# A change to a kernel

A Trainium2 kernel in raw Bass. Each change is traced through the code before it is run; then its result is given, and at the end why.

## The inputs

From the reference program:

~~~python
D_MODEL = 1024
BATCH = 1
SEQ = 1024
DEPTH = 1
DEC_BATCH = 8
DEC_SEQ = 1
PAST_LEN = 256
PAGE_SIZE = 128
N_META = 16
N_HEADS_A = 4
DH_QK = 64
DV_A = 2 * DH_QK
W_A = N_HEADS_A * DV_A
QK_W = N_HEADS_A * 2 * DH_QK
W_C = D_MODEL - W_A
CONV_WIDTH = 3
D_MIX = W_A + W_C
D_PROJ = 2 * QK_W + W_A + 3 * W_C
SPLITS = [QK_W, 2 * QK_W, 2 * QK_W + W_A, 2 * QK_W + W_A + W_C, 2 * QK_W + W_A + 2 * W_C]
N_BUCKETS = 32
MAX_EXACT = N_BUCKETS // 2
MAX_DISTANCE = 128
N_GROUPS = 4
EXPERTS_PER_GROUP = 8
N_EXPERTS = N_GROUPS * EXPERTS_PER_GROUP
TOP_K = 2
D_FF = 256
Q_BLOCK = 128
EPS = 1e-5
NEG_INF = -1e30
ATTN_SCALE = DH_QK ** -0.5
kernel_name = "hymba_diffattn_shortconv_hiermoe_step"
_drawn_inputs = setup_inputs
def setup_inputs(seed: int = 0) -> dict:
    key = jax.random.key(seed)
    ks = jax.random.split(key, 32)
    f32 = jnp.float32
    n_pages = PAST_LEN // PAGE_SIZE
    n_pool = (DEC_BATCH * n_pages * 5) // 4
    nrm = lambda kk, shape, scale=1.0: jax.random.normal(kk, shape, f32) * scale
    gain = lambda kk, shape: 1.0 + 0.02 * jax.random.normal(kk, shape, f32)
    page_table = jax.random.permutation(ks[5], n_pool)[:DEC_BATCH * n_pages]
    page_table = page_table.reshape(DEC_BATCH, n_pages).astype(jnp.int32)
    return {
        "x_prompt": nrm(ks[0], (BATCH, SEQ, D_MODEL)),
        "x_sample": nrm(ks[1], (DEC_BATCH, DEC_SEQ, D_MODEL)),
        "cache_k": nrm(ks[2], (DEPTH, n_pool, PAGE_SIZE, N_HEADS_A, 2, DH_QK)),
        "cache_v": nrm(ks[3], (DEPTH, n_pool, PAGE_SIZE, N_HEADS_A, DV_A)),
        "state_conv": nrm(ks[4], (DEPTH, DEC_BATCH, CONV_WIDTH - 1, W_C)),
        "page_table": page_table,
        "meta_tokens": nrm(ks[6], (N_META, D_MODEL)),
        "rel_bias": nrm(ks[7], (N_BUCKETS, N_HEADS_A), 0.5),
        "w_in": nrm(ks[8], (DEPTH, D_MODEL, D_PROJ), D_MODEL ** -0.5),
        "w_out": nrm(ks[9], (DEPTH, D_MIX, D_MODEL), D_MIX ** -0.5),
        "norm_attn": gain(ks[10], (DEPTH, D_MODEL)),
        "norm_ffn": gain(ks[11], (DEPTH, D_MODEL)),
        "lambda_q1": nrm(ks[12], (DEPTH, DH_QK), 0.1),
        "lambda_k1": nrm(ks[13], (DEPTH, DH_QK), 0.1),
        "lambda_q2": nrm(ks[14], (DEPTH, DH_QK), 0.1),
        "lambda_k2": nrm(ks[15], (DEPTH, DH_QK), 0.1),
        "attn_subln": gain(ks[16], (DEPTH, DV_A)),
        "conv_w": nrm(ks[17], (DEPTH, CONV_WIDTH, W_C), CONV_WIDTH ** -0.5),
        "conv_norm": gain(ks[18], (DEPTH, W_C)),
        "router_group": nrm(ks[19], (DEPTH, D_MODEL, N_GROUPS), D_MODEL ** -0.5),
        "router_expert": nrm(ks[20], (DEPTH, D_MODEL, N_EXPERTS), D_MODEL ** -0.5),
        "w_gate": nrm(ks[21], (DEPTH, N_EXPERTS, D_MODEL, D_FF), D_MODEL ** -0.5),
        "w_up": nrm(ks[22], (DEPTH, N_EXPERTS, D_MODEL, D_FF), D_MODEL ** -0.5),
        "w_down": nrm(ks[23], (DEPTH, N_EXPERTS, D_FF, D_MODEL), D_FF ** -0.5),
        "norm_final": gain(ks[24], (D_MODEL,)),
    }
def setup_inputs(seed=0):
    import zlib
    import numpy as np
    out = dict(_drawn_inputs(seed))
    spreads = {}
    factors = {'attn_subln': 3.165,
     'norm_final': 8.15,
     'norm_ffn': 3.5,
     'lambda_q2': 5.648,
     'conv_norm': 5.926}
    for name, (base, spread) in spreads.items():
        noise = np.random.default_rng([zlib.crc32(name.encode()), seed]).standard_normal(out[name].shape)
        drawn = base * np.exp(spread * noise) if base else spread * noise
        out[name] = __import__('jax').numpy.asarray(drawn.astype(out[name].dtype))
    for name, factor in factors.items():
        out[name] = (out[name] * factor).astype(out[name].dtype)
    return out
~~~

## The kernel

This version passes the check below. Parts that the changes do not touch are left out, as marked.

~~~python
from contextlib import ExitStack
import math
import numpy as np
import concourse.bass as bass
from concourse import mybir
F32 = mybir.dt.float32
F32R = mybir.dt.float32r
I32 = mybir.dt.int32
ALU = mybir.AluOpType
ACT = mybir.ActivationFunctionType
AX = mybir.AxisListType
P = 128
D = 1024
SEQ, META, DEC = 1024, 16, 8
TOK = META + SEQ + DEC
PROMPT = META + SEQ
NT = -(-TOK // P)
ROWS = [min(P, TOK - P * i) for i in range(NT)]
# ... lines 19 to 26 left out
NE, NG, EPG = 32, 4, 8
# ... lines 28 to 35 left out
CB = 96
OV = -(-TOK // CB) - 1
XB = 22
# ... lines 39 to 44 stand in the diff
    nf = np.maximum(n, 16).astype(np.float32)
    log_b = 16 + (np.log(nf / np.float32(16)) / np.float32(math.log(8.0)) * np.float32(16)).astype(np.int32)
    return np.where(n < 16, n, np.minimum(log_b, 31))
def constants():
    cols, at = [], {}
    def put(name, a):
        a = np.broadcast_to(np.asarray(a, np.float32), (P, np.shape(a)[-1]))
        at[name] = (sum(c.shape[1] for c in cols), a.shape[1])
        cols.append(a)
    r = np.arange(P)
    put("ident", np.eye(P))
    put("mhalf", np.full(NT * 4, -0.5))
    put("flip", np.eye(P)[::-1])
    put("before", (r[:, None] < r[None, :]).astype(np.float32))
    put("ones", np.ones(P))
    put("iota128", r)
    row = r[:, None] + P * np.arange(NT)[None, :]
# ... lines 62 to 68 stand in the diff
    put("pair", (r[:, None] // 2 == np.arange(32)[None, :]).astype(np.float32))
    put("quad", (r[:, None] % 4 == np.arange(4)[None, :]).astype(np.float32))
    put("eps", [EPS])
    table = np.concatenate(cols, 1)
    dist = (STRIP - 1) - np.arange(GW)
    hot = np.zeros((NE + 1, GW), np.float32)
    hot[np.where(dist >= 0, t5_bucket(np.maximum(dist, 0)), NE), np.arange(GW)] = 1.0
    return table, at, hot
def step_kernel(nc, I, O):
# ... lines 78 to 85 left out
    h_dram = dram("residual", (TOK, D))
    hn_dram = dram("normed", (TOK, D))
    y_dram = dram("expert_rows", (CB * MAXB, D))
    ctx = ExitStack()
    with ctx:
        cursor = [nc.sbuf_base + (-nc.sbuf_base) % 64]
        def at(name, shape, dt, offset):
            return nc.alloc_sbuf_tensor_at(name, shape, dt, offset=offset)
# ... lines 94 to 107 left out
        def C(name, rows=P):
            a, n = CAT[name]
            return cst[0:rows, a:a + n]
# ... lines 111 to 122 left out
        logits = keep("logits", [P, NT, NG + NE])
# ... lines 124 to 128 left out
        UB = 5
        ust = keep("ust", [P, UB, 20])
        hst = keep("hst", [P, 2, 4])
        gate_w = keep("gate_w", [P, 2, NT])
        addr = keep("addr", [P, 2 * NT], I32)
# ... lines 134 to 141 left out
        rks = keep("rks", [P, 3, 2, NT])
        gs = keep("gs", [P, 6, NT])
        r0 = region(200192)
# ... lines 145 to 153 left out
        r_sc = r0 + 127488
        r_at = r0 + 144128
        r_on = r0 + 148736
        r_o = r0 + 149760
# ... lines 158 to 207 left out
        pj = [bank(f"pj{i}") for i in range(6)]
# ... lines 209 to 216 left out
        def cols(i):
            return slice(P * i, P * i + ROWS[i])
# ... lines 219 to 222 left out
            def did(ins):
                ins.then_inc(s, 1)
                n[0] = n[0] + 1
                return n[0]
# ... lines 227 to 229 left out
        s_fill = sem("s_fill")
# ... lines 231 to 234 left out
        s_zero = sem("s_zero")
        s_lam = sem("s_lam")
        s_lexp = sem("s_lexp")
        s_ssq = sem("s_ssq")
        s_pool = sem("s_pool")
        s_step = sem("s_step")
        s_rstd = sem("s_rstd")
        s_xn = sem("s_xn")
# ... lines 243 to 245 left out
        s_bias = sem("s_bias")
# ... lines 247 to 289 left out
        s_lge = sem("s_lge")
        s_dconst = sem("s_dconst")
# ... lines 292 to 428 left out
        def store_rows(sp, kind, h):
# ... lines 430 to 432 left out
            part = slice(P * h, P * (h + 1))
# ... lines 434 to 453 left out
        def store_tile(sp, i):
            M = ROWS[i]
            sp.wait_ge(s_hx, 2 * i + 2)
            sp.dma_start(h_dram[cols(i)], h_sb[0:M, i % 2, :]).then_inc(s_hst[i % 2], 16)
            sp.wait_ge(s_hn, i + 1)
            sp.dma_start(hn_dram[cols(i)], hn[0:M, i % 2, :]).then_inc(s_hnst[i % 2], 16)
        def load_page(sp, n):
            b = n // PAGES
            if n == 0:
                sp.dma_start(pages_sb[:], I["page_table"].rearrange("(o b) n -> o (b n)", o=1)).then_inc(s_pt, 16)
# ... lines 464 to 470 left out
            if n % PAGES == 0:
                if n >= 4:
                    sp.wait_ge(s_pair, n - 2)
                sp.dma_start(q_all[:, b % 2, :], bass.AP(tensor=qs_dram.tensor, offset=QKW * b, ap=[[0, P], [1, QKW]])).then_inc(s_qall[b % 2], 16)
            sp.dma_start(k_page[:, n % KR, :], kp_rows[bass.ds(page, 1)].rearrange("a s c -> (a s) c")).then_inc(s_k4[b % 2], 16)
        def load_values(sp, b):
            for n in (PAGES * b, PAGES * b + 1):
# ... lines 478 to 480 left out
                sp.dma_start(v_page[n % 4][:], vp_rows[bass.ds(page, 1)].rearrange("a s c -> (a s) c")).then_inc(s_v4[b % 2], 16)
# ... lines 482 to 491 left out
        def sync_ad(sp):
            load_x(sp, 0)
            sp.dma_start(cst[:, 0:NFIRST], c_table[:, 0:NFIRST]).then_inc(s_first, 16)
            sp.dma_start(g_in[:], bass.AP(tensor=I["norm_attn"].tensor, offset=0, ap=[[0, P], [1, D]])).then_inc(s_const, 16)
# ... lines 496 to 512 left out
            for s in range(SLOTS):
# ... lines 514 to 520 left out
                        if FINAL[w_last_user(n)] == g:
                            load_w(sp, n)
                if (h := head_at(s, 6)) is not None and h + 1 < H:
# ... lines 524 to 533 stand in the diff
                    for n in range(KR):
                        load_page(sp, n)
                for n in range(KR, DEC * PAGES):
                    if PAGE_SLOT[n - KR] == s:
                        load_page(sp, n)
                if s == 30:
                    load_wo(sp, 0)
                    sp.wait_ge(s_ch, FINAL[NB - 2] + 1)
                    sp.dma_start(g_ffn[:], bass.AP(tensor=I["norm_ffn"].tensor, offset=0, ap=[[0, P], [1, D]])).then_inc(s_dconst, 16)
                    load_xr(sp, 0)
                if s == 32:
                    for m in range(2, 8):
                        load_wo(sp, m)
                    sp.dma_start(router[:, :, 0:NG], I["router_group"][0].rearrange("(k p) c -> p k c", p=P)).then_inc(s_dconst, 16)
                    sp.dma_start(router[:, :, NG:NG + NE], I["router_expert"][0].rearrange("(k p) c -> p k c", p=P)).then_inc(s_dconst, 16)
# ... lines 549 to 551 left out
                    sp.dma_start(O["conv_sample"][0, :, 0], I["state_conv"][0, :, 1]).then_inc(s_cout, 16)
# ... lines 553 to 578 left out
        def low_w(eng, n):
            eng.wait_ge(s_whi, n + 1)
            w = w_slot(n)
            eng.tensor_tensor(w_lo[w][:], w_raw[w][:], w_hi[w][:].bitcast(F32), ALU.subtract).then_inc(s_wlo, 1)
        def dve_low_wo(dve, m):
            hi, lo = (wc_hi, wc_lo) if m < 4 else (wa_hi, wa_lo)
            dve.wait_ge(s_whi, NB + m + 1)
            dve.tensor_tensor(lo[:, m % 4, :], wo_raw[m][:], hi[:, m % 4, :].bitcast(F32), ALU.subtract).then_inc(s_wol, 1)
        def pool_root(pool, did, t):
# ... lines 588 to 591 left out
            pool.wait_ge(s_pool, did.n[0])
            did(pool.tensor_scalar(ust[0:M, x, 17:18], ust[0:M, x, 16:17], 1.0 / P, EPS, ALU.mult, ALU.add))
            pool.wait_ge(s_pool, did.n[0])
            did(pool.tensor_tensor(ust[0:M, x, 18:19], ust[0:M, x, 17:18], C("mhalf", M)[:, 0:1], ALU.pow))
            pool.wait_ge(s_pool, did.n[0])
# ... lines 597 to 656 left out
        def act_evac(act, g):
# ... lines 658 to 661 left out
            part = slice(t0, t0 + tn)
# ... lines 663 to 706 left out
        def act_ad(act):
# ... lines 708 to 747 left out
            for s in range(SLOTS):
# ... lines 749 to 802 left out
                if s < NU:
# ... lines 804 to 806 left out
                    for c in range(2):
                        act.activation(sc[s % SB][0:M, c, 0:keys(i)], sc[s % SB][0:M, c, 0:keys(i)], ACT.Exp, bias=ust[0:M, s % UB, 8 + c:9 + c],
                                       accum_out=ust[0:M, s % UB, 10 + c:11 + c]).then_inc(s_exp, 1)
# ... lines 810 to 953 left out
        def pe_ad(pe):
            pe.wait_ge(s_first, 16)
            ident = C("ident")
# ... lines 957 to 1118 left out
        def dve_scores(dve, did, s):
# ... lines 1120 to 1127 left out
            for p, (k0, kn) in enumerate(key_pieces(i)):
                m0 = P * (NT - 1) - P * i + k0
                for c in range(2):
                    u = PIE[s] + 2 * p + c
                    dve.wait_ge(s_sc, u + 1)
                    dve.tensor_tensor_reduce(out=sc[s % SB][0:M, c, k0:k0 + kn], in0=pj[2 + c][0:M, 0:kn], in1=strip[0:M, m0:m0 + kn],
                                             scale=1.0, scalar=-3.0e38, op0=ALU.add, op1=ALU.max,
                                             accum_out=ust[0:M, x, 3 * c + p:3 * c + p + 1]).then_inc(s_sb, 1)
# ... lines 1136 to 1146 left out
        def dve_ad(dve, did):
# ... lines 1148 to 1175 left out
            for m in range(2):
                dve.tensor_tensor_reduce(out=lj[:], in0=lq[:, 2 * m, :], in1=lq[:, 2 * m + 1, :], scale=1.0, scalar=0.0,
                                         op0=ALU.mult, op1=ALU.add, accum_out=lamw[:, m:m + 1]).then_inc(s_lam, 1)
                dve.wait_ge(s_lam, m + 1)
            dve.wait_ge(s_lexp, 1)
            dve.scalar_tensor_tensor(lamw[:, 4:5], lamw[:, 3:4], -LAM_INIT, lamw[:, 2:3], ALU.add, ALU.subtract).then_inc(s_lam, 1)
            dve.wait_ge(s_lam, 3)
            dve.wait_ge(s_bias, 3)
            for s in range(SLOTS):
# ... lines 1185 to 1204 left out
                if (i := tile_at(s, L_T)) is not None:
# ... lines 1206 to 1210 left out
                    for b in range(2):
                        part = slice(512 * b, 512 * (b + 1))
                        dve.scalar_tensor_tensor(xr[i % 2][0:M, part], pj[b][0:M, :], crstd[0:M, i:i + 1], xr[i % 2][0:M, part],
                                                 ALU.mult, ALU.add).then_inc(s_t, 1)
                if (i := tile_at(s, L_H)) is not None:
# ... lines 1216 to 1223 left out
                    for b in range(2):
                        part = slice(512 * b, 512 * (b + 1))
                        dve.tensor_tensor(h_sb[0:M, i % 2, part], pj[2 + b][0:M, :], xr[i % 2][0:M, part], ALU.add).then_inc(s_hx, 1)
# ... lines 1227 to 1229 left out
                    if i == 0:
                        dve.wait_ge(s_dconst, 48)
# ... lines 1232 to 1241 left out
                    dve_sample_weights(dve, did)
                if s == S_OUT + 1:
                    dve_sample_last(dve)
# ... lines 1245 to 1253 stand in the diff
                    route_top2(dve, did, 5, TE)
        NS = DEC * H * 2
        k_page = at("k_page", [P, KR, QKW], F32, r_p[0])
# ... lines 1257 to 1276 left out
        s_k4 = [sem("s_k4_0"), sem("s_k4_1")]
        s_v4 = [sem("s_v4_0"), sem("s_v4_1")]
# ... lines 1279 to 1295 left out
        def dve_page(dve, did, n):
            b, g = n // PAGES, n % PAGES
            dve.wait_ge(s_k4[b % 2], 32 * (b // 2 + 1))
# ... lines 1299 to 1303 left out
        def pe_sample(pe, s):
# ... lines 1305 to 1310 left out
            elif s == S_WEIGHTS:
# ... lines 1312 to 1314 left out
                pe.matmul(smp[0:DEC * H, 256:257], C("pair", NS), p64[:, PAST:PAST + 1], start=True, stop=True).then_inc(s_smp, 1)
            elif s != S_OUT:
                pe.wait_ge(s_ak, 1)
                for b in (2 * (s - S_VALUES), 2 * (s - S_VALUES) + 1):
                    pe.wait_ge(s_v4[b % 2], 32 * (b // 2 + 1))
# ... lines 1320 to 1323 left out
        def dve_sample(dve, did, s):
# ... lines 1325 to 1352 left out
            elif s == S_OUT:
# ... lines 1354 to 1357 left out
                dve.tensor_tensor_reduce(out=v32[:], in0=o32[:], in1=o32[:], scale=1.0, scalar=0.0, op0=ALU.mult, op1=ALU.add,
                                         accum_out=st32[:, 1:2]).then_inc(s_q32, 1)
# ... lines 1360 to 1378 left out
        RD = 4
# ... lines 1380 to 1396 left out
        ev = at("ev", [P, 2, NT], F32, r_on + 544)
        xlf = at("xlf", [P, XB + 1], F32, r_on + 640)
# ... lines 1399 to 1409 left out
        xl = at("xl", [P, XB // 2, NE], F32, r0 + 81472)
# ... lines 1411 to 1434 left out
        s_slots = sem("s_slots")
# ... lines 1436 to 1441 left out
        def over_rows(ap, outer, n):
            return spread(ap, [[0, outer], [1, n]])
        def route_top2(dve, did, t0, t1):
            def do(ins):
                did(ins)
                dve.wait_ge(s_step, did.n[0])
            T = t1 - t0
            dve.wait_ge(s_lge, t1)
# ... lines 1450 to 1461 left out
            dve.tensor_tensor(grp[:, 1, t0:t1], g, each(gs[:, 0, t0:t1], T, NG), ALU.subtract).then_inc(s_rx, 1)
            do(dve.tensor_tensor(eq[:, t0:t1], over_rows(C("codeg"), T, NE), each(gs[:, 1, t0:t1], T, NE), ALU.not_equal))
# ... lines 1464 to 1469 left out
            if t1 == NT:
                do(dve.tensor_tensor(eq[:, t0:t1], hot2[:, 0, t0:t1], hot2[:, 1, t0:t1], ALU.add))
                dve.tensor_tensor(mark[:, 1 + t0:1 + t1, :], eq[:, t0:t1], each(C("valid")[:, t0:t1], T, NE), ALU.mult).then_inc(s_mark, 1)
            else:
                dve.tensor_tensor(mark[:, 1 + t0:1 + t1, :], hot2[:, 0, t0:t1], hot2[:, 1, t0:t1], ALU.add).then_inc(s_mark, 1)
            dve.tensor_tensor(gs[:, 2, t0:t1], ms[:, 1, t0:t1], ms[:, 0, t0:t1], ALU.subtract).then_inc(s_rx, 1)
# ... lines 1476 to 1488 left out
        def route_place(dve, did, t0, t1):
            T = t1 - t0
            dve.wait_ge(s_step, did.n[0])
            for c in range(2):
                dve.tensor_tensor(place_hot[:, c, t0:t1], over_rows(C("iota128"), T, CB), each(rk0[:, c, t0:t1], T, CB), ALU.is_equal).then_inc(s_ph, 1)
        def dve_r(dve, did):
            def do(ins):
                did(ins)
                dve.wait_ge(s_step, did.n[0])
# ... lines 1498 to 1505 left out
            dve.sem_inc(s_slots, 1)
        def route_more(dve, did, n, counted=s_step):
            def do(ins):
                did(ins)
                dve.wait_ge(counted, did.n[0])
            nx = [nxs[:, i, NE:2 * NE] for i in range(2)]
            upto, below = nx_ps[:, NE:2 * NE], nx_ps[:, NE - 1:2 * NE - 1]
# ... lines 1513 to 1518 stand in the diff
                do(dve.tensor_tensor(over_e[:], spread(cnt, [[1, NE], [0, OV]]), over_rows(C("over"), NE, OV), ALU.is_gt))
                do(dve.tensor_reduce(nx[0], over_e[:], AX.X, ALU.add))
            elif n == 1:
                for i, d in enumerate((1, 2, 4, 8, 16)):
# ... lines 1523 to 1543 left out
            elif n in (7, 9, 11):
                if n > 7:
                    dve.wait_ge(s_pm, n - 6)
                for j in (n - 7, n - 6):
                    c, t0 = j // 3, 3 * (j % 3)
                    if j >= 2:
                        dve.wait_ge(s_pm, j)
# ... lines 1551 to 1565 stand in the diff
            elif n == 12:
                dve.wait_ge(s_pm, 7)
                do(dve.tensor_scalar(slot_x[0:CB, :], list_x, 0.0, 4096.0, ALU.is_equal, ALU.mult))
                do(dve.scalar_tensor_tensor(slot_x[0:CB, :], list_x, -1.0, slot_x[0:CB, :], ALU.add, ALU.add))
                do(dve.tensor_copy(slot_tok[0:CB, NE:MAXB], slot_x[0:CB, :]))
                dve.sem_inc(s_slots, 1)
        def gates(dve, did):
            def do(ins):
                did(ins)
                dve.wait_ge(s_step, did.n[0])
            dve.wait_ge(s_re, 4)
# ... lines 1577 to 1584 stand in the diff
            act.activation(onesR[:], C("ones"), ACT.Copy).then_inc(s_re, 1)
        def act_gates(act):
            act.wait_ge(s_rx, 6)
            act.activation(grp[:, 2], grp[:, 1], ACT.Exp).then_inc(s_re, 1)
            act.activation(gs[:, 4, :], gs[:, 2, :], ACT.Exp).then_inc(s_re, 1)
# ... lines 1590 to 1629 left out
        s_er = [sem(f"s_er{i}") for i in range(3 * RD)]
# ... lines 1631 to 1633 left out
        s_xg = [sem(f"s_xg{i}") for i in range(RD)]
        s_xt = sem("s_xt")
        s_xthi = sem("s_xthi")
        s_xtlo = sem("s_xtlo")
        s_gu = sem("s_gu")
# ... lines 1639 to 1643 left out
        s_dn = sem("s_dn")
        s_y0 = sem("s_y0")
        s_y1 = sem("s_y1")
        s_yst = [sem("s_yst0"), sem("s_yst1")]
        s_ally = sem("s_ally")
        s_turn = s_gsb
        s_more = s_lexp
# ... lines 1651 to 1655 left out
        def turn(n):
            return n // RD + 1 if isinstance(n, int) else n - NE + NE // RD + 1
        def yturn(n):
            return n // 2 if isinstance(n, int) else n - NE + NE // 2
        def load_piece(sp, n, q, r, m, expert):
            if not isinstance(n, int):
                sp.wait_ge(s_dn, n)
# ... lines 1663 to 1668 stand in the diff
            else:
                src = w[bass.ds(expert, 1)].rearrange("a (p f) c -> p (a f c)", p=P)
                dst = e_raw[r][:, q, :]
            sp.dma_start(dst, src).then_inc(s_er[3 * r + q], 16)
        def store_block(act, n, par):
            act.wait_ge(s_y0, n + 1)
            act.wait_ge(s_y1, n + 1)
            act.dma_start(y_rows[:, bass.ds(n, 1), :], yo[0:CB, par:par + 1, :]).then_inc(s_yst[par], 16)
        def high(act, n, q, r, par):
            act.wait_ge(s_er[3 * r + q], 16 * turn(n))
            if after(n, 2):
                act.wait_ge(s_dn if q == 2 else s_gu, n - 1)
            act.activation(e_hi(par, q), e_raw[r][:, q, :], ACT.Copy).then_inc(s_hi[q], 1)
        def low(eng, n, q, r, par):
            eng.wait_ge(s_hi[q], n + 1)
            eng.tensor_tensor(e_lo[r][:, q, :], e_raw[r][:, q, :], e_hi(par, q).bitcast(F32), ALU.subtract).then_inc(s_lo[q], 1)
        def gather(pool, n, r):
            if n >= RD:
                pool.wait_ge(s_xt, 2 * (n - RD) + 2)
            pool.indirect_dma_start(xg[r][0:CB, :], None, hn_dram, bass.IndirectOffsetOnAxis(ap=slot_tok[0:CB, n:n + 1], axis=0),
                                    bounds_check=TOK - 1, oob_is_err=False).then_inc(s_xg[r], 16)
        def gather_more(pool, n, r):
            pool.wait_ge(s_xt, 2 * n)
            pool.tensor_copy(idx_cur[0:CB, r:r + 1], slot_tok[0:CB, bass.ds(n, 1)]).then_inc(s_idx, 1)
            pool.wait_ge(s_idx, n - NE + 1)
            pool.sem_inc(s_turn, 1)
            pool.indirect_dma_start(xg[r][0:CB, :], None, hn_dram, bass.IndirectOffsetOnAxis(ap=idx_cur[0:CB, r:r + 1], axis=0),
                                    bounds_check=TOK - 1, oob_is_err=False).then_inc(s_xg[r], 16)
        def pe_xt(pe, n, r):
            pe.wait_ge(s_xg[r], 16 * turn(n))
            rows = xg[r][0:CB, :].rearrange("s (p k) -> s k p", k=KC)
            for q in range(2):
# ... lines 1701 to 1704 left out
                ins.then_inc(s_xt, 1)
        def act_xt(act, n, par):
            for q in range(2):
                act.wait_ge(s_xt, 2 * n + q + 1)
                if after(n, 2) and q == 0:
                    act.wait_ge(s_gu, n - 1)
                act.activation(xT_hi[:, par, 4 * q:4 * q + 4, :].rearrange("p c t -> p (c t)"), xb[q][:, 0:4 * CB], ACT.Copy).then_inc(s_xthi, 1)
        def dve_xt(dve, n, par):
            for q in range(2):
                dve.wait_ge(s_xthi, 2 * n + q + 1)
                dve.tensor_tensor(xT_lo[:, par, 4 * q:4 * q + 4, :].rearrange("p c t -> p (c t)"), xb[q][:, 0:4 * CB],
                                  xT_hi[:, par, 4 * q:4 * q + 4, :].rearrange("p c t -> p (c t)").bitcast(F32), ALU.subtract).then_inc(s_xtlo, 1)
        def pe_gu(pe, n, r, par, k0, k1):
# ... lines 1718 to 1727 left out
            if k1 == KC:
                ins.then_inc(s_gu, 1)
        def act_silu(act, n, par):
            act.wait_ge(s_gu, n + 1)
# ... lines 1732 to 1747 left out
        def act_ht(act, n):
            act.wait_ge(s_ht, n + 1)
            if after(n, 1):
                act.wait_ge(s_dn, n)
            act.activation(hT_hi[:].rearrange("p f t -> p (f t)"), ht_bank[:, 0:2 * CB], ACT.Copy).then_inc(s_hthi, 1)
        def dve_ht(dve, n):
            dve.wait_ge(s_hthi, n + 1)
            dve.tensor_tensor(hT_lo[:].rearrange("p f t -> p (f t)"), ht_bank[:, 0:2 * CB], hT_hi[:].rearrange("p f t -> p (f t)").bitcast(F32),
                              ALU.subtract).then_inc(s_htlo, 1)
        def pe_dn(pe, n, r, par):
# ... lines 1758 to 1762 left out
            for f in range(2):
                for a, (x, w) in enumerate(((hT_hi, e_hid[par][:]), (hT_hi, e_lo[r][:, 2, :]), (hT_lo, e_hid[par][:]))):
                    for b in range(2):
                        o = D * f + 512 * b
                        ins = pe.matmul(dn[b][0:CB, :], x[:, f, :], w[:, o:o + 512], start=(f == 0 and a == 0), stop=(f == 1 and a == 2))
            ins.then_inc(s_dn, 1)
        def y_half(eng, n, par, b):
            eng.wait_ge(s_dn, n + 1)
            if after(n, 2):
# ... lines 1772 to 1778 stand in the diff
                if lists is not None:
# ... lines 1780 to 1785 stand in the diff
                load_piece(sp, 2, q, 2, 0, 2)
            load_piece(sp, 3, 1, 3, 0, 3)
            sp.wait_ge(s_lge, NT)
            sp.wait_ge(s_hsq, NT)
            sp.wait_ge(s_xg[0], 16)
            for q in (0, 2):
                load_piece(sp, 3, q, 3, 0, 3)
            for n in range(NE):
# ... lines 1794 to 1796 left out
                if n >= 1 and n + RD - 1 < NE:
                    load_piece(sp, n + RD - 1, 2, (n - 1) % RD, (n - 1) // RD + 1, n + RD - 1)
            def body(n, r, par, x):
                expert = sp.value_load(xlist[0:1, bass.ds(x, 1)], min_val=0, max_val=NE - 1)
                for q in (1, 0, 2):
                    load_piece(sp, n, q, r, 0, expert)
                sp.wait_ge(s_dn, n + 1)
# ... lines 1804 to 1809 stand in the diff
        def pool_m(pool, did):
            pool.wait_ge(s_slots, 1)
            for w in range(2):
# ... lines 1813 to 1816 left out
            for n in range(NE):
                if n + 3 < NE:
                    gather(pool, n + 3, (n + 3) % RD)
            def body(n, r, par, x):
# ... lines 1821 to 1827 stand in the diff
                    high(act, n + 1, 0, (n + 1) % RD, (n + 1) % 2)
                if 0 <= n - 2:
                    store_block(act, n - 2, n % 2)
                if 0 <= n - 1 < NE:
                    act_ht(act, n - 1)
                if 2 <= n < NE:
                    high(act, n, 2, n % RD, n % 2)
# ... lines 1835 to 1843 left out
            def body(n, r, par, x):
# ... lines 1845 to 1852 left out
                act.wait_ge(s_yst[par], 16 * (yturn(n) + 1))
                act.sem_inc(s_turn, 1)
            more_blocks(act, body)
            act.sem_inc(s_more, 1)
        def dve_m(dve, did):
            for n in range(-2, NE + 1):
# ... lines 1859 to 1866 left out
                if 2 <= n + 1 < NE:
                    low(dve, n + 1, 1, (n + 1) % RD, (n + 1) % 2)
                if 0 <= n - 1:
                    dve_ht(dve, n - 1)
                if 2 <= n + 1 < NE:
# ... lines 1872 to 1880 stand in the diff
                low(dve, n, 1, r, par)
                low(dve, n, 0, r, par)
                low(dve, n, 2, r, par)
                dve_xt(dve, n, par)
                dve_mult(dve, n, par)
                dve_ht(dve, n)
            def lists(dve):
                more = tally(s_hx)
# ... lines 1889 to 1895 stand in the diff
                    pe_gu(pe, n, n % RD, n % 2, 0, KC // 2)
                if 0 <= n - 1:
                    pe_ht(pe, n - 1)
                if 0 <= n < NE:
                    pe_gu(pe, n, n % RD, n % 2, KC // 2, KC)
# ... lines 1901 to 1904 left out
            def body(n, r, par, x):
# ... lines 1906 to 1908 left out
                pe_dn(pe, n, r, par)
            def lists(pe):
                for j in (7, 9, 11):
# ... lines 1912 to 1931 stand in the diff
        s_fn = sem("s_fn")
        s_fout = s_wo[0:RF]
# ... lines 1934 to 1944 stand in the diff
                r, o = i % RF, f_h[i]
                y = O["y_prompt"][0]
                if i == 0:
# ... lines 1948 to 1955 left out
            for r in range(RF):
                tiles = len(range(r, NT, RF))
                sp.wait_ge(s_fout[r], FO0 + 16 * (tiles + (r == (NT - 1) % RF)))
            for s, v in ((s_kout, 48 * H), (s_vout, 48 * H), (s_cout, 48)):
                sp.wait_ge(s, v)
        def pool_f(pool, did):
            pool.wait_ge(s_ally, 1)
# ... lines 1963 to 2044 stand in the diff
            sync_ad(sp)
            sp_m(sp)
            sp_f(sp)
        @block.gpsimd
        def _(pool):
            did = tally(s_pool)
# ... lines 2051 to 2079 left out
    ins = {k: nc.dram_tensor(f"in_{k}", arrays[f"in_{k}"].shape, mybir.dt.from_np(arrays[f"in_{k}"].dtype), kind="ExternalInput").ap()
           for k in inputs}
# ... lines 2082 to 2085 left out
~~~

## The check

Each version is built for the chip and then run in the instruction-level simulator with its race detector on. The run must end, and the outputs must be finite and agree with the reference within bounds. A version can fail by a data race, a semaphore race, a deadlock, NaN or inf, wrong values, a read of memory that it has not written, or a refusal by the build. The simulator fills memory that was never written with NaN and refuses most reads of bytes that still belong to an earlier tile. The race detector takes semaphore waits and drains, with what follows from them, as order. Queue order serves between TensorE's matmuls and transposes, except in the row-tile case below; on another engine it does not order a compute instruction's write after an earlier compute instruction's read, whatever the distance. It also counts as data races, when nothing orders them, two engines on one PSUM bank and 32-partition quadrant, reads included; two matmuls from different row tiles of one tiling mode into one bank and quadrant; and two Pool instructions in which different Q7 cores both read or both write the same 16 partitions, the cores being counted from each operand's start partition. A wait on an engine's compute instruction covers its earlier compute instructions. Most reads of SBUF or PSUM bytes last written under another tensor's name are refused, padding included.

## Change 1, to the kernel above

~~~diff
--- before.py
+++ after.py
@@ -39,6 +39,8 @@
 MAXB = NE + XB
 assert XB >= 2 * TOK // (CB + 1)
 BIG = 1.0e30
+ORDER = [(p % NG) * EPG + p // NG for p in range(NE)]
+FIRSTS = (EPG - 1) * NG
 CODE = 95.0
 def t5_bucket(n):
     n = np.asarray(n)
@@ -62,7 +64,8 @@
     put("token1", np.where(row < TOK, row + 1, 0))
     put("over", CB * (np.arange(OV) + 1))
     put("code", CODE - np.arange(NE))
-    put("codeg", CODE - np.repeat(np.arange(NG), EPG))
+    put("codeg", CODE - np.arange(NE) % NG)
+    put("hop", np.append(np.diff(ORDER), 0))
     put("valid", (r[:, None] + P * np.arange(NT)[None, :] < TOK).astype(np.float32))
     put("even", (r[:, None] % 2 == 0).astype(np.float32))
     put("odd", (r[:, None] % 2 == 1).astype(np.float32))
@@ -524,10 +527,10 @@
                     store_rows(sp, "v", h + 1)
                 if (h := head_at(s, 8)) is not None and h + 1 < H:
                     store_rows(sp, "k", h + 1)
-                if 1 <= s <= XB:
+                if 1 <= s <= MAXB - FIRSTS:
                     if s == 1:
                         sp.wait_ge(s_lam, 3)
-                    sp.dma_start(y_dram.rearrange("(p b) (q c) -> p b q c", b=MAXB, c=256)[:, NE + s - 1:NE + s].rearrange("p a q c -> p (a q) c"),
+                    sp.dma_start(y_dram.rearrange("(p b) (q c) -> p b q c", b=MAXB, c=256)[:, FIRSTS + s - 1:FIRSTS + s].rearrange("p a q c -> p (a q) c"),
                                  bass.AP(tensor=zero_row.tensor, offset=zero_row.offset, ap=[[zero_row.ap[0][0], CB], [0, 4], [1, 256]])).then_inc(s_fill, 16)
                 if s == 28:
                     load_wo(sp, 1)
@@ -1245,9 +1248,11 @@
                 if (i := tile_at(s, L_LG)) is not None:
                     M = ROWS[i]
                     if i == 0:
-                        dve.wait_ge(s_fill, 16 * XB)
+                        dve.wait_ge(s_fill, 16 * (MAXB - FIRSTS))
                     dve.wait_ge(s_lg, i + 1)
-                    dve.tensor_copy(logits[0:M, i, :], pj[4][0:M, 0:NG + NE]).then_inc(s_lge, 1)
+                    did(dve.tensor_copy(logits[0:M, i, 0:NG], pj[4][0:M, 0:NG]))
+                    dve.tensor_copy(logits[0:M, i, NG:NG + NE].rearrange("p (m g) -> p m g", g=NG),
+                                    pj[4][0:M, NG:NG + NE].rearrange("p (g m) -> p m g", g=NG)).then_inc(s_lge, 1)
                 if s == S_EARLY - 3:
                     route_top2(dve, did, 0, 5)
                 if s == S_EARLY:
@@ -1513,6 +1518,7 @@
             flat = [rk[:, i].rearrange("p a b -> p (a b)") for i in range(7)]
             sb = [rks[:, i].rearrange("p a b -> p (a b)") for i in range(3)]
             evf = ev[:].rearrange("p a b -> p (a b)")
+            swap, gap = rks[:, 1, 0], rks[:, 1, 1]
             if n == 0:
                 did(dve.memset(nxs[:, :, 0:NE], 0.0))
                 did(dve.tensor_copy(rk[:, 0], rk0[:]))
@@ -1551,15 +1557,20 @@
                     dve.tensor_tensor(place_x[:, j % 2], over_rows(C("iota128"), 3, CB), each(rk[:, 3, c, t0:t0 + 3], 3, CB), ALU.is_equal).then_inc(s_ph, 1)
             elif n == 6:
                 do(dve.tensor_copy(sb[2], flat[5]))
-                do(dve.scalar_tensor_tensor(flat[6], flat[3], float(MAXB), sb[2], ALU.mult, ALU.add))
-                did(dve.tensor_copy(addr[:], flat[6]))
+                do(dve.scalar_tensor_tensor(sb[0], flat[3], float(MAXB), sb[2], ALU.mult, ALU.add))
+                did(dve.tensor_tensor(swap, ev[:, 0], ev[:, 1], ALU.is_lt))
+                do(dve.tensor_tensor(gap, rks[:, 0, 1], rks[:, 0, 0], ALU.subtract))
+                do(dve.tensor_tensor(gap, gap, swap, ALU.mult))
+                did(dve.tensor_tensor(rks[:, 2, 0], rks[:, 0, 0], gap, ALU.add))
+                do(dve.tensor_tensor(rks[:, 2, 1], rks[:, 0, 1], gap, ALU.subtract))
+                do(dve.tensor_copy(addr[:], sb[2]))
             elif n == 8:
                 for b in range(2):
                     part = slice(XB // 2 * b, XB // 2 * (b + 1))
                     do(dve.tensor_tensor(xl[:], each(C("iota128")[:, part], XB // 2, NE), over_rows(upto, XB // 2, NE), ALU.is_ge))
+                    do(dve.tensor_tensor(xl[:], xl[:], over_rows(C("hop"), XB // 2, NE), ALU.mult))
                     do(dve.tensor_reduce(xlf[:, part], xl[:], AX.X, ALU.add))
             elif n == 10:
-                do(dve.tensor_scalar(xlf[:, 0:XB], xlf[:, 0:XB], float(NE - 1), None, ALU.min))
                 do(dve.tensor_copy(xlf[:, XB:XB + 1], nxs[:, 1, 2 * NE - 1:2 * NE]))
                 do(dve.tensor_copy(xlist[:], xlf[:]))
                 dve.sem_inc(s_slots, 1)
@@ -1577,8 +1588,12 @@
             do(dve.tensor_reduce(gs[:, 3, :], grp[:, 2], AX.X, ALU.add))
             do(dve.tensor_scalar(gs[:, 5, :], gs[:, 4, :], 1.0, None, ALU.add))
             do(dve.tensor_tensor(gs[:, 3, :], gs[:, 3, :], gs[:, 5, :], ALU.mult))
-            do(dve.reciprocal(gate_w[:, 0, :], gs[:, 3, :]))
-            do(dve.tensor_tensor(gate_w[:, 1, :], gate_w[:, 0, :], gs[:, 4, :], ALU.mult))
+            do(dve.reciprocal(gs[:, 5, :], gs[:, 3, :]))
+            do(dve.tensor_tensor(gs[:, 3, :], gs[:, 5, :], gs[:, 4, :], ALU.mult))
+            do(dve.tensor_tensor(gs[:, 4, :], gs[:, 3, :], gs[:, 5, :], ALU.subtract))
+            do(dve.tensor_tensor(gs[:, 4, :], gs[:, 4, :], rks[:, 1, 0], ALU.mult))
+            did(dve.tensor_tensor(gate_w[:, 0, :], gs[:, 5, :], gs[:, 4, :], ALU.add))
+            do(dve.tensor_tensor(gate_w[:, 1, :], gs[:, 3, :], gs[:, 4, :], ALU.subtract))
         def act_route_consts(act):
             act.wait_ge(s_wol, 8)
             act.activation(beforeR[:], C("before"), ACT.Copy).then_inc(s_re, 1)
@@ -1663,6 +1678,7 @@
             elif n >= RD:
                 sp.wait_ge(s_dn if q == 2 else s_gu, n - RD + 1)
             w = I[("w_gate", "w_up", "w_down")[q]][0]
+            expert = ORDER[expert] if isinstance(expert, int) else expert
             if q < 2:
                 src = w[bass.ds(expert, 1)].rearrange("a (p k) f -> p (a k f)", p=P)
                 dst = e_raw[r][:, q, :]
@@ -1772,7 +1788,7 @@
                 eng.wait_ge(s_yst[par], 16 * yturn(n))
             part = slice(512 * b, 512 * (b + 1))
             eng.activation(yo[0:CB, par, part], dn[b][0:CB, :], ACT.Copy).then_inc(s_y0 if b == 0 else s_y1, 1)
-        def more_blocks(eng, body, lists=None):
+        def more_blocks(eng, body, lists=None, again=None):
             eng.wait_ge(s_slots, 2)
             extra = eng.value_load(xlist[0:1, XB:XB + 1], min_val=0, max_val=XB)
             with eng.If(extra > 0):
@@ -1780,6 +1796,8 @@
                     lists(eng)
                 with eng.Fori(0, XB) as x:
                     body(NE + x, RD - 1, 1, x)
+                if again is not None:
+                    again(eng)
         def sp_m(sp):
             sp.wait_ge(s_dm, 2 * NT)
             for q in (1, 0, 2):
@@ -1804,6 +1822,8 @@
                 sp.sem_inc(s_turn, 1)
             final_loads(sp)
             more_blocks(sp, body)
+            sp.wait_ge(s_dn, NE)
+            sp.dma_start(g_fin[:], bass.AP(tensor=I["norm_final"].tensor, offset=0, ap=[[0, P], [1, D]])).then_inc(s_dconst, 16)
             for w in range(2):
                 sp.wait_ge(s_yst[w], 16 * (NE // 2))
             sp.sem_inc(s_ally, 1)
@@ -1821,7 +1841,13 @@
                 gather_more(pool, n, r)
             def lists(pool):
                 pool.wait_ge(s_slots, 3)
-            more_blocks(pool, body, lists)
+            def again(pool):
+                pool.wait_ge(s_more, 2)
+                pool.wait_ge(s_f1, F10 + NT)
+                for i in range(NT):
+                    first_rows(pool, i, s_fagain)
+            first_gathers(pool)
+            more_blocks(pool, body, lists, again)
         def act_m(act):
             for n in range(-2, NE + 2):
                 if 2 <= n + 1 < NE:
@@ -1872,9 +1898,14 @@
                     low(dve, n + 1, 0, (n + 1) % RD, (n + 1) % 2)
                 if 0 <= n < NE:
                     low(dve, n, 2, n % RD, n % 2)
+                    if n == NE - 1:
+                        for i in range(3):
+                            first_sum(dve, i)
                     dve_mult(dve, n, n % 2)
                 if n >= 5 and n % 2 and n // 2 in (2, 3, 4, 5, 6, 8, 10):
                     route_more(dve, did, n // 2)
+                if n == 23:
+                    gates(dve, did)
                 if n + 2 < NE:
                     dve_xt(dve, n + 2, n % 2)
             def body(n, r, par, x):
@@ -1889,7 +1920,17 @@
                 more.n[0] = 2 * NT
                 for j in (7, 9, 11, 12):
                     route_more(dve, more, j, s_hx)
-            more_blocks(dve, body, lists)
+            def again(dve):
+                dve.wait_ge(s_fagain, FG0 + 16 * NT)
+                for i in range(NT):
+                    first_sum(dve, i, s_fagain2)
+                dve.wait_ge(s_fagain2, FS0 + NT)
+            for i in range(3, NT):
+                first_sum(dve, i)
+            more_blocks(dve, body, lists, again)
+            dve.wait_ge(s_f1, F10 + NT)
+            dve.sem_inc(s_fsum, 1)
+            diagonals(dve)
         def pe_m(pe):
             for n in range(-2, NE + 1):
                 if 0 <= n < NE:
@@ -1912,20 +1953,28 @@
                     pe_more(pe, j)
             more_blocks(pe, body, lists)
         RF = 4
-        f_h = [at(f"f_h{i}", [P, D], F32, r0 + 4096 * i if i < 6 else r0 + 83456 + 4096 * (i - 6)) for i in range(NT)]
-        g_fin = at("g_fin", [P, D], F32, r0 + 83456 + 12288)
-        f_y = [at(f"f_y{i}", [P, 2, D], F32, r0 + 24576 + 8192 * i if i < 6 else r_o + 8192 * (i - 6)) for i in range(NT)]
-        f_junk = at("f_junk", [P, D], F32, r0 + 83456 + 16384)
-        s_fh = s_k4 + s_v4
+        o_s2 = r0 + 24576
+        f_h = [at(f"f_h{i}", [P, D], F32, r0 + 83456 + 4096 * i if i < 6 else r0 + 4096 * (i - 6)) for i in range(NT)]
+        f_a = [at(f"f_a{i}", [P, D], F32, (r_sc + 4096 * i + 128 * (i // 2)) if i < 3 else (r0 + 4096 * i) if i < 6 else o_s2 + 4096 * (i - 6))
+               for i in range(NT)]
+        f_b = [at(f"f_b{i}", [P, D], F32, r_o + 4096 * i if i < 6 else o_s2 + 4096 * (i - 3)) for i in range(NT)]
+        g_fin = at("g_fin", [P, D], F32, r0 + 49152)
+        f_diag = at("f_diag", [P, NT, P], F32, r0 + 49152 + 4096)
+        fsq = at("fsq", [P, NT, 4], F32, r0 + 49152 + 8704)
+        s_fh = s_k4 + s_v4[0:1]
         FH0 = 16 * DEC * PAGES // 2
+        s_fa = s_xg[0:3]
+        FA0 = [16 * NE // RD] * 3
         s_fy = [sem(f"s_fy{i}") for i in range(NT)]
+        s_f1, F10 = s_ssq, NT
+        s_fagain, FG0 = s_xg[0], 16 * NE // RD + 48
+        s_fagain2, FS0 = s_rstd, NT
         LR = 4
         s_fs = sem("s_fs")
-        s_fdiag = s_zero
-        s_fsum = s_bias
-        BY_PE = [i for i in range(NT) if i not in (0, 3, 6, 7, NT - 1)]
-        f_diag = at("f_diag", [P, NT, P], F32, r0 + 73728)
-        fsq = at("fsq", [P, NT, 4], F32, r0 + 73728 + 4608)
+        s_fdiag, FD0 = s_zero, 1
+        s_fsum, FB0 = s_bias, 3
+        s_fpe, FP0 = s_xn, NT
+        BY_PE = [1, 2, 4, 5]
         f_bank = [(pj[0], pj[1]), (pj[3], pj[2]), (pj[4], pj[5]), (tp[0], tp[1])]
         s_fq = sem("s_fq")
         s_fr = sem("s_fr")
@@ -1934,11 +1983,37 @@
         FO0 = 16
         def final_loads(sp):
             sp.wait_ge(s_dn, NE - 3)
-            sp.dma_start(g_fin[:], bass.AP(tensor=I["norm_final"].tensor, offset=0, ap=[[0, P], [1, D]])).then_inc(s_dconst, 16)
-            for i in (6, 7, 8, 0, 1, 2, 3, 4, 5):
+            for i in range(NT):
+                if i == 6:
+                    sp.wait_ge(s_dn, NE - 2)
+                sp.dma_start(f_h[i][0:ROWS[i], :], h_dram[cols(i)]).then_inc(s_fh[i // 3], 16)
+        def first_rows(pool, i, s):
+            M = ROWS[i]
+            pool.indirect_dma_start(f_a[i][0:M, :], None, y_dram, bass.IndirectOffsetOnAxis(ap=addr[0:M, i:i + 1], axis=0)).then_inc(s, 16)
+        def first_gathers(pool):
+            pool.wait_ge(s_slots, 2)
+            for w in range(2):
+                pool.wait_ge(s_yst[w], 16 * FIRSTS // 2)
+            for i in range(NT):
                 if i == 0:
-                    sp.wait_ge(s_dn, NE - 2)
-                sp.dma_start(f_h[i][0:ROWS[i], :], h_dram[cols(i)]).then_inc(s_fh[i % RF], 16)
+                    pool.wait_ge(s_xt, 2 * (NE - 1))
+                if i == 3:
+                    pool.wait_ge(s_dn, NE - 2)
+                if i == 6:
+                    pool.wait_ge(s_gu, NE - 1)
+                first_rows(pool, i, s_fa[i // 3])
+        def first_sum(dve, i, again=None):
+            M = ROWS[i]
+            if again is None:
+                dve.wait_ge(s_fh[i // 3], FH0 + 48)
+                dve.wait_ge(s_fa[i // 3], FA0[i // 3] + 48)
+            dve.scalar_tensor_tensor(f_a[i][0:M, :], f_a[i][0:M, :], gate_w[0:M, 0, i:i + 1], f_h[i][0:M, :],
+                                     ALU.mult, ALU.add).then_inc(s_f1 if again is None else again, 1)
+        def diagonals(dve):
+            dve.wait_ge(s_more, 2)
+            for i in BY_PE:
+                M = ROWS[i]
+                dve.tensor_scalar(f_diag[0:M, i, :], C("ident", M), gate_w[0:M, 1, i:i + 1], None, ALU.mult).then_inc(s_fdiag, 1)
         def sp_f(sp):
             def out(i):
                 sp.wait_ge(s_fn, i + 1)
@@ -1963,82 +2038,79 @@
             pool.wait_ge(s_more, 2)
             def root(i):
                 M = ROWS[i]
-                pool.wait_ge(s_fq, i + 1)
+                pool.wait_ge(s_fq, SQ[i])
+                if i in BY_PE:
+                    did(pool.tensor_tensor(fsq[0:M, i, 0:1], fsq[0:M, i, 0:1], fsq[0:M, i, 3:4], ALU.add))
+                    pool.wait_ge(s_pool, did.n[0])
                 did(pool.tensor_scalar(fsq[0:M, i, 1:2], fsq[0:M, i, 0:1], 1.0 / D, EPS, ALU.mult, ALU.add))
                 pool.wait_ge(s_pool, did.n[0])
                 pool.tensor_tensor(fsq[0:M, i, 2:3], fsq[0:M, i, 1:2], C("mhalf", M)[:, 0:1], ALU.pow).then_inc(s_fr, 1)
             for i in range(NT):
                 M = ROWS[i]
-                for c in range(2):
-                    pool.indirect_dma_start(f_y[i][0:M, c, :], None, y_dram,
-                                            bass.IndirectOffsetOnAxis(ap=addr[0:M, NT * c + i:NT * c + i + 1], axis=0)).then_inc(s_fy[i], 16)
+                pool.indirect_dma_start(f_b[i][0:M, :], None, y_dram,
+                                        bass.IndirectOffsetOnAxis(ap=addr[0:M, NT + i:NT + i + 1], axis=0)).then_inc(s_fy[i], 16)
                 if i >= LR:
                     root(i - LR)
             for i in range(NT - LR, NT):
                 root(i)
+        SQ = [i + 1 + sum(j <= i for j in BY_PE) for i in range(NT)]
         def act_f(act):
             act.wait_ge(s_ally, 1)
             for i in range(NT):
                 M = ROWS[i]
-                act.wait_ge(s_fs, 2 * i + 2)
                 if i >= 1:
-                    act.wait_ge(s_fq, i)
-                act.activation(f_junk[0:M, :], f_h[i][0:M, :], ACT.Square, accum_out=fsq[0:M, i, 0:1]).then_inc(s_fq, 1)
+                    act.wait_ge(s_fq, SQ[i - 1])
+                if i in BY_PE:
+                    n = BY_PE.index(i)
+                    act.wait_ge(s_fpe, FP0 + n + 1)
+                    for b in range(2):
+                        act.activation(f_a[i][0:M, 512 * b:512 * (b + 1)], f_bank[n][b][0:M, :], ACT.Square,
+                                       accum_out=fsq[0:M, i, 3 * b:3 * b + 1]).then_inc(s_fq, 1)
+                        if b == 0:
+                            act.wait_ge(s_fq, SQ[i] - 1)
+                else:
+                    act.wait_ge(s_fs, 1 + sum(j not in BY_PE for j in range(i)))
+                    act.activation(f_a[i][0:M, :], f_b[i][0:M, :], ACT.Square, accum_out=fsq[0:M, i, 0:1]).then_inc(s_fq, 1)
         def dve_f(dve, did):
-            gates(dve, did)
             dve.wait_ge(s_ally, 1)
             dve.wait_ge(s_dconst, 64)
             def norm(i):
-                M, r = ROWS[i], i % RF
+                M = ROWS[i]
                 dve.wait_ge(s_fr, i + 1)
-                dve.scalar_tensor_tensor(f_h[i][0:M, :], f_h[i][0:M, :], fsq[0:M, i, 2:3], g_fin[0:M, :], ALU.mult, ALU.mult).then_inc(s_fn, 1)
-            for i in BY_PE:
-                M = ROWS[i]
-                dve.tensor_scalar(f_diag[0:M, i, :], C("ident", M), gate_w[0:M, 0, i:i + 1], None, ALU.mult).then_inc(s_fdiag, 1)
-            for i in range(NT):
-                M, r = ROWS[i], i % RF
                 if i in BY_PE:
                     n = BY_PE.index(i)
-                    dve.wait_ge(s_fy[i], 32)
-                    dve.wait_ge(s_fsum, 3 + n + 1)
                     for b in range(2):
                         part = slice(512 * b, 512 * (b + 1))
-                        dve.scalar_tensor_tensor(f_h[i][0:M, part], f_y[i][0:M, 1, part], gate_w[0:M, 1, i:i + 1], f_bank[n % 4][b][0:M, :],
-                                                 ALU.mult, ALU.add).then_inc(s_fs, 1)
+                        ins = dve.scalar_tensor_tensor(f_h[i][0:M, part], f_bank[n][b][0:M, :], fsq[0:M, i, 2:3], g_fin[0:M, part], ALU.mult, ALU.mult)
+                        if b == 0:
+                            did(ins)
+                    ins.then_inc(s_fn, 1)
                 else:
-                    dve.wait_ge(s_fh[r], FH0 + 16 * len(range(r, NT, RF)))
-                    dve.wait_ge(s_fy[i], 32)
-                    for c in range(2):
-                        dve.scalar_tensor_tensor(f_h[i][0:M, :], f_y[i][0:M, c, :], gate_w[0:M, c, i:i + 1], f_h[i][0:M, :],
-                                                 ALU.mult, ALU.add).then_inc(s_fs, 1)
-                        if c == 0:
-                            dve.wait_ge(s_fs, 2 * i + 1)
+                    dve.scalar_tensor_tensor(f_h[i][0:M, :], f_b[i][0:M, :], fsq[0:M, i, 2:3], g_fin[0:M, :], ALU.mult, ALU.mult).then_inc(s_fn, 1)
+            for i in range(NT):
+                M = ROWS[i]
+                if i not in BY_PE:
+                    dve.wait_ge(s_fy[i], 16)
+                    dve.scalar_tensor_tensor(f_b[i][0:M, :], f_b[i][0:M, :], gate_w[0:M, 1, i:i + 1], f_a[i][0:M, :],
+                                             ALU.mult, ALU.add).then_inc(s_fs, 1)
                 if i >= 2:
                     norm(i - 2)
             for i in range(NT - 2, NT):
                 norm(i)
         def pe_f(pe):
-            pe.wait_ge(s_ally, 1)
+            pe.wait_ge(s_fsum, FB0 + 1)
             pe.wait_ge(s_more, 2)
-            for i in range(RF):
-                pe.wait_ge(s_fh[i], FH0 + 16 * len(range(i, NT, RF)))
-            def residual(n):
-                M = ROWS[BY_PE[n]]
-                if n >= 4:
-                    pe.wait_ge(s_fs, 2 * BY_PE[n - 4] + 2)
-                for b in range(2):
-                    pe.matmul(f_bank[n % 4][b][0:M, :], C("ident", M)[:, 0:M], f_h[BY_PE[n]][0:M, 512 * b:512 * (b + 1)], start=True, stop=False)
-            for n in range(min(4, len(BY_PE))):
-                residual(n)
             for n, i in enumerate(BY_PE):
                 M = ROWS[i]
-                pe.wait_ge(s_fdiag, 1 + n + 1)
-                pe.wait_ge(s_fy[i], 32)
                 for b in range(2):
-                    ins = pe.matmul(f_bank[n % 4][b][0:M, :], f_diag[0:M, i, 0:M], f_y[i][0:M, 0, 512 * b:512 * (b + 1)], start=False, stop=True)
-                ins.then_inc(s_fsum, 1)
-                if n + 4 < len(BY_PE):
-                    residual(n + 4)
+                    pe.matmul(f_bank[n][b][0:M, :], C("ident", M)[:, 0:M], f_a[i][0:M, 512 * b:512 * (b + 1)], start=True, stop=False)
+            pe.wait_ge(s_fdiag, FD0 + len(BY_PE))
+            for n, i in enumerate(BY_PE):
+                M = ROWS[i]
+                pe.wait_ge(s_fy[i], 16)
+                for b in range(2):
+                    ins = pe.matmul(f_bank[n][b][0:M, :], f_diag[0:M, i, 0:M], f_b[i][0:M, 512 * b:512 * (b + 1)], start=False, stop=True)
+                ins.then_inc(s_fpe, 1)
         block = ctx.enter_context(nc.Block())
         @block.sync
         def _(sp):
~~~

### Trace

1. Diff in order.
 - `ORDER`, `FIRSTS = 28`, changed constant table `codeg` and new one `hop`.
 - Zero fill widened to blocks 28..53, `s_fill` to 16*26.
 - Logits copied in two parts, experts permuted.
 - `route_more` 6, 8, 10: swap into `addr`, `hop` sums into `xlist`.
 - `gates`: weights swapped, moved to block 23.
 - `load_piece` maps static experts through `ORDER`.
 - `more_blocks` gains `again`; `g_fin` is loaded later.
 - `first_gathers`, `first_sum`, `diagonals` added; buffers `f_h`, `f_a`, `f_b`, `g_fin`, `f_diag`, `fsq` relocated; semaphores reused.
 - `pool_f`, `act_f`, `dve_f`, `pe_f` rewritten for one late gather per tile and four PE tiles.

2. Permutation. `ORDER[p] = (p % 4)*8 + p//4`: p=0 gives 0, p=1 gives 8, p=5 gives 9, p=31 gives 31. The copy `"p (g m) -> p m g"` puts expert 8g+m at position 4m+g, whose `ORDER` is 8g+m. `codeg` at position p is 95 - p%4, the group. Both views are [M,8,4], and VectorE may read PSUM. The second copy carries `s_lge`; a wait on it covers the first, and `did` keeps the tally exact.

3. `xlist`. The sum of `hop` over the first k positions is `ORDER[k] - ORDER[0] = ORDER[k]`. The last `hop` is 0, so k=32 gives `ORDER[31]` = 31. The removed `min` is therefore not needed, and `value_load` stays within 0..31. Static loads use `ORDER[n]`, dynamic ones a real expert. They agree.

4. Is a first row always in a block below 28? Both experts of a token share group g, with positions g, g+4 .. g+28. The lower is at most g+24, so at most 27. The swap must put the lower position in half 0. `swap = ev0 < ev1` does that if `ev` holds codes `CODE - p`; the lines that write `ev` are left out, so its sense cannot be confirmed.

5. Address arithmetic. `sb[0]` is rks[:,0]; `swap` and `gap` are the halves of rks[:,1]. The `do` after `gap` waits also for `swap`. New halves are a0+gap and a1-gap with gap = swap*(a1-a0), written over rks[:,2] after the read of `sb[2]` was waited for. `do` then precedes the `addr` copy. Integers below 2^24 are exact.
 `gates` at 23 comes after step 6 (block 13); printed steps 8 and 10 do not write rks[:,1]. Gates become g0+swap*(g1-g0) and g1 minus the same, matching the rows. Its `s_re` 4 needs `act_gates`; that call is left out, though it is not in the printed `act_f`.

6. Fill. s = 1..26 gives 26 DMAs, blocks 28..53, `s_fill` 416; DVE waits 16*26 before the first logits. Real stores of 28..31 follow routing, hence follow that wait. The owner of `zero_row` bytes is left out.

7. First gathers. `s_yst[w] >= 16*14` means blocks 0..27 stored, since block n's `y_half` waits for the store of n-2. Overflow rows read zero fill and are regathered by `again`. Could Act's stores of blocks 28..31 race the reads of `y_dram`? Actual rows are in blocks below 28 or at least 32, disjoint from them. This holds by address; a detector that counted the whole table would object, and that behaviour is not shown.

8. Memory. `f_a` 0..2 sit at r_sc, +4096, +8320, written after `s_xt >= 62`, so blocks 28, 29, 30 are transposed. The spacing is consistent with the `xg` ring, whose offsets are left out. `f_h` 0..5 occupy r0+83456..108032 after `s_dn` 29 (block 28 done). `f_h` 6..8 and `f_a` 3..5 fill r0..24576 after `s_dn` 30. `f_a` 6..8 take o_s2..+12288 after `s_gu` 31, within the 16384 bytes of gate and up; the down piece starts at 16384 and is only met by `f_b` 7 and 8 after `s_ally`. `g_fin`, `f_diag`, `fsq` take 49152..53248, 53248..57856, 57856..58000, after `s_dn` 32 or `s_more` 2. No overlap among them.

9. Semaphore reuse. `s_xg[0..2]` each end the blocks at 128; PE's waits for 128 are passed before `s_xt` 62, so added increments cannot meet them. Three gathers each give 176. Overflow uses `s_xg[3]` only. `s_fh`: 8 pages each on `s_k4[0]`, `s_k4[1]` and 8 on `s_v4[0]`, 128, plus 48. `again` adds 144 on `s_xg[0]` from 176 = `FG0`. `s_dconst` reaches 64 with `g_fin`. Base counts of `s_ssq`, `s_rstd`, `s_xn` rest on left-out lines.

10. Deadlock at block 31. DVE waits for gathers 0..2, needing Act's store of 27 (Act trip 29), `s_xt` 62 and `s_slots` 2 (DVE trip 21). Loads need `s_dn` 29. None needs DVE trip 31. Gathers 3..8 need `s_dn` 30 and `s_gu` 31, both from PE trip 30. In the `If`, Pool waits `s_more` 2, which Act raises after its blocks; DVE has finished its bodies by then. It closes.

11. Final phase. PE waits `s_fsum` 4, raised after `s_f1` shows every first sum done, and `s_more` 2 after Act's reads. Four tiles use eight distinct banks, so nothing is reused. The first matmul of each bank has start, the second adds, as the Trainium skill's PSUM page requires. Act reads a bank after `s_fpe`; DVE's norm of it waits `s_fr`, behind Pool's wait on `SQ[i]` = 1,3,5,6,8,10,11,12,13. Act increments match those. Act's junk write to `f_a` follows PE's read by `s_fpe` or DVE's by `s_fs`. `f_h` is overwritten after `s_f1` or `s_fagain2`. The `s_fn` on half 1 covers half 0.

12. Weighing. No printed line yields a fault. The riskiest new access is the early gather from `y_dram`, closed by `pool.wait_ge(s_yst[w], 16 * FIRSTS // 2)` together with the group ordering. Remaining doubt lies in the sense of `ev`, the base counts and how the detector sizes that gather. The forecast is a pass.

Verdict before the run: it passes the check (chance of passing: 69 in 100).

### Result

The version passed the check. It also gave the right result on a Trainium2 chip.

## Why change 1 passed

A near version failed with a data race:

~~~text
RaceCondition: Single-core race (core 0)
WRITE(g_fin_232) without proper synchronization with prior op READ(e_lo3_168) which is PE instruction #4474, but this WRITE is only synchronized with PE instructions through #4472. The current op is SDMA packets on HWDGE queue of SP (qSPDynamicHW) engines 0,1,2,3,4,5,6,7,8,9,10,11,12,13,14,15 (#300 on engine 0).
Prior Instruction I-11711 :  PE Matmult out=[dt.float32@pj1_set:[[512, 96], [1, 512]]] in=[dt.float32r@e_lo3_168_set:[[6144, 128], [2048, 2], [1, 256]], dt.float32r@xT_hi_177_set+768:[[1536, 128], [1, 96]]] start_tensor_calc=False stop_tensor_calc=False tile_size=(128, 128) tile_position=(0, 0) 
[cut]
~~~

From that version to this one:

~~~diff
--- before.py
+++ after.py
@@ -1823,4 +1823,5 @@
             final_loads(sp)
             more_blocks(sp, body)
+            sp.wait_ge(s_dn, NE)
             sp.dma_start(g_fin[:], bass.AP(tensor=I["norm_final"].tensor, offset=0, ap=[[0, P], [1, D]])).then_inc(s_dconst, 16)
             for w in range(2):
@@ -1927,8 +1928,8 @@
             for i in range(3, NT):
                 first_sum(dve, i)
-            diagonals(dve)
             more_blocks(dve, body, lists, again)
             dve.wait_ge(s_f1, F10 + NT)
             dve.sem_inc(s_fsum, 1)
+            diagonals(dve)
         def pe_m(pe):
             for n in range(-2, NE + 1):
@@ -2010,5 +2011,5 @@
                                      ALU.mult, ALU.add).then_inc(s_f1 if again is None else again, 1)
         def diagonals(dve):
-            dve.wait_ge(s_dn, NE)
+            dve.wait_ge(s_more, 2)
             for i in BY_PE:
                 M = ROWS[i]
~~~

The change could most easily break where final-phase buffers reuse weight slot 3. `g_fin` is placed at `r0 + 49152`, and the near run shows that these bytes overlap `e_lo3`. PE still reads that buffer for block 31, whose slot is 31 % 4 = 3.

In the near version, SP's last printed `s_dn` wait before the `g_fin` load, when no extra block runs, is `sp.wait_ge(s_dn, NE - 2)`. That count of 30 covers the down products of blocks 0 to 29 only. The message names the pair: the DMA's WRITE of `g_fin_232` against PE #4474 reading `e_lo3_168`, with order only through #4472. The offset `+768` on `xT_hi`, the stationary operand, is parity 1, so the reader is likely block 31's gate/up product.

The new `sp.wait_ge(s_dn, NE)` makes SP wait until block 31's down product is done, and a wait on PE covers its earlier instructions. The deciding rule is the check's: queue order on SP does not order a DMA against PE's reads; a semaphore wait does.

`f_diag`, at `r0 + 49152 + 4096`, lies in the same slot. Extra blocks run as `body(NE + x, RD - 1, 1, x)`, again slot 3. `diagonals` therefore now follows `more_blocks` and waits `s_more` 2. The message does not show a failure of the near version's earlier placement; not run separately.

The trace in hindsight. The forecast was right. Step 8 decided it: it put `g_fin`, `f_diag` and `fsq` at 49152 to 58000 and gave their guards as "after `s_dn` 32 or `s_more` 2". It quoted neither line and did not name PE's reads of `e_lo3` as the danger, and step 12 ranked the early gather as riskiest instead.



The pass settles step 7's doubt about stores of blocks 28 to 31 beside the gather, in the simulator. It also supports the sense of `ev` in step 4 and the base counts in step 9. Steps 4, 5, 6, 8 and 9 rested partly on left-out lines: the writer of `ev`, the call of `act_gates`, the owner of `zero_row`, the `xg` offsets and the base counts. Step 10's PE trip for `s_dn` 30 did too.

To carry over. When a final-phase buffer is moved onto a ring slot, find the last block that reads the bytes it takes, including optional extra blocks, and check that the writer waits for that block's last read of them on the path where the extra blocks are skipped as well.
